# Reordering the tail of the layer-0 schedule so that chunk 2 is finished before chunk 1, with the first FFN units following the same order

A Trainium2 kernel in Tile, reviewed for correctness before it was run.

## The reference

~~~python
import math
import jax, jax.numpy as jnp
from jax import lax
import numpy as np
D_MODEL = 1024
BATCH = 1
SEQ = 1024
DEPTH = 2
DEC_BATCH = 8
DEC_SEQ = 1
PAST_LEN = 8192
PAGE_SIZE = 128
N_EVEN = (DEPTH + 1) // 2
N_ODD = DEPTH // 2
HGRN_WIDTH = D_MODEL // 2
HGRN_EXPAND = 128
HGRN_HEADS = HGRN_WIDTH // HGRN_EXPAND
HGRN_DK = HGRN_EXPAND
HGRN_DV = HGRN_WIDTH // HGRN_HEADS
HGRN_CHUNK = 64
CONF_WIDTH = D_MODEL - HGRN_WIDTH
CONF_KERNEL = 31
SC_WIDTH = D_MODEL
SC_KERNEL = 3
D_FF = 256 * math.ceil(8 * D_MODEL / 3 / 256)
EVEN_IN = 4 * HGRN_WIDTH + 2 * CONF_WIDTH
ALPHA = (2 * DEPTH) ** 0.25
BETA = (8 * DEPTH) ** -0.25
LN_EPS = 1e-5
RMS_EPS = 1e-6
kernel_name = "hgrn2_conformer_shortconv_hybrid_step"
def _layernorm(x, w, b):
    xf = x.astype(jnp.float32)
    mu = jnp.mean(xf, axis=-1, keepdims=True)
    var = jnp.mean(jnp.square(xf - mu), axis=-1, keepdims=True)
    return ((xf - mu) * lax.rsqrt(var + LN_EPS) * w.astype(jnp.float32) + b.astype(jnp.float32)).astype(x.dtype)
def _causal_dwconv(u_ext, w):
    c = u_ext.shape[-1]
    return lax.conv_general_dilated(u_ext, w.astype(u_ext.dtype)[:, None, :], window_strides=(1,), padding='VALID',
                                    dimension_numbers=('NWC', 'WIO', 'NWC'), feature_group_count=c)
def _hgrn2_recurrence(q, k, v, g, s0):
    bsz, t_len, n_h = q.shape[:3]
    L = math.gcd(t_len, HGRN_CHUNK)
    n = t_len // L
    def to_chunks(a):
        return a.reshape(bsz, n, L, n_h, a.shape[-1]).transpose(1, 0, 3, 2, 4)
    tri = jnp.tril(jnp.ones((L, L), dtype=bool))
    def step(S, inp):
        qc, kc, vc, gc = inp
        b = jnp.cumsum(gc, axis=2)
        o = jnp.einsum('bhtk,bhkv->bhtv', qc * jnp.exp(b), S)
        diff = b[:, :, :, None, :] - b[:, :, None, :, :]
        decay = jnp.exp(jnp.where(tri[:, :, None], diff, -jnp.inf))
        scores = jnp.einsum('bhtk,bhsk,bhtsk->bhts', qc, kc, decay)
        o = o + jnp.einsum('bhts,bhsv->bhtv', scores, vc)
        b_last = b[:, :, -1:, :]
        S = jnp.exp(b_last[:, :, 0, :, None]) * S + jnp.einsum('bhsk,bhsv->bhkv', kc * jnp.exp(b_last - b), vc)
        return S, o
    s_final, o = lax.scan(step, s0.astype(jnp.float32), (to_chunks(q), to_chunks(k), to_chunks(v), to_chunks(g)))
    o = o.transpose(1, 0, 3, 2, 4).reshape(bsz, t_len, n_h, v.shape[-1])
    return o, s_final
def _even_mixer(x, s0, conf_buf, w_in, w_out, lb, gnorm_w, dw_w, dw_b, cln_w, cln_b):
    bsz, t_len, _ = x.shape
    f32 = jnp.float32
    p = x @ w_in
    hw = HGRN_WIDTH
    zq = p[..., 0:hw]
    zf = p[..., hw:2 * hw]
    vi = p[..., 2 * hw:3 * hw]
    zg = p[..., 3 * hw:4 * hw]
    ca = p[..., 4 * hw:4 * hw + CONF_WIDTH]
    cg = p[..., 4 * hw + CONF_WIDTH:]
    zf32 = zf.astype(f32)
    lb = lb.astype(f32)
    logf = jnp.logaddexp(jnp.log(lb), jnp.log1p(-lb) + jax.nn.log_sigmoid(zf32))
    kk = (1.0 - lb) * jax.nn.sigmoid(-zf32)
    qq = jax.nn.silu(zq.astype(f32)) * (HGRN_DK ** -0.5)
    shp_k = (bsz, t_len, HGRN_HEADS, HGRN_DK)
    o, s_new = _hgrn2_recurrence(qq.reshape(shp_k), kk.reshape(shp_k),
                                 vi.astype(f32).reshape(bsz, t_len, HGRN_HEADS, HGRN_DV),
                                 logf.reshape(shp_k), s0)
    o = o * lax.rsqrt(jnp.mean(jnp.square(o), axis=-1, keepdims=True) + RMS_EPS) * gnorm_w.astype(f32)
    o = o.reshape(bsz, t_len, HGRN_WIDTH) * jax.nn.silu(zg.astype(f32))
    u = ca * jax.nn.sigmoid(cg)
    u_ext = jnp.concatenate([conf_buf.astype(u.dtype), u], axis=1)
    c = _causal_dwconv(u_ext, dw_w) + dw_b
    c = jax.nn.silu(_layernorm(c, cln_w, cln_b))
    y = jnp.concatenate([o.astype(x.dtype), c.astype(x.dtype)], axis=-1) @ w_out
    return y, s_new.astype(s0.dtype), u_ext[:, -(CONF_KERNEL - 1):].astype(conf_buf.dtype)
def _odd_mixer(x, sc_buf, w_in, conv_w, w_out):
    p = x @ w_in
    bg = p[..., :SC_WIDTH]
    cg = p[..., SC_WIDTH:2 * SC_WIDTH]
    xv = p[..., 2 * SC_WIDTH:]
    z = cg * xv
    z_ext = jnp.concatenate([sc_buf.astype(z.dtype), z], axis=1)
    y = bg * _causal_dwconv(z_ext, conv_w)
    return y @ w_out, z_ext[:, -(SC_KERNEL - 1):].astype(sc_buf.dtype)
def _swiglu(x, w1, w3, w2):
    return (jax.nn.silu(x @ w1) * (x @ w3)) @ w2
def _trunk(x, s_hgrn, s_conf, s_sconv, lbs, w_in_even, w_out_even, hgrn_gnorm_w, conf_dw_w, conf_dw_b,
           conf_ln_w, conf_ln_b, sc_w_in, sc_conv_w, sc_w_out, ffn_w1, ffn_w3, ffn_w2,
           ln_mix_w, ln_mix_b, ln_ffn_w, ln_ffn_b):
    new_h, new_c, new_s = [], [], []
    for l in range(DEPTH):
        if l % 2 == 0:
            e = l // 2
            m, sh, cb = _even_mixer(x, s_hgrn[e], s_conf[e], w_in_even[e], w_out_even[e], lbs[e],
                                    hgrn_gnorm_w[e], conf_dw_w[e], conf_dw_b[e], conf_ln_w[e], conf_ln_b[e])
            new_h.append(sh)
            new_c.append(cb)
        else:
            o = l // 2
            m, sb = _odd_mixer(x, s_sconv[o], sc_w_in[o], sc_conv_w[o], sc_w_out[o])
            new_s.append(sb)
        x = _layernorm(ALPHA * x + m, ln_mix_w[l], ln_mix_b[l])
        x = _layernorm(ALPHA * x + _swiglu(x, ffn_w1[l], ffn_w3[l], ffn_w2[l]), ln_ffn_w[l], ln_ffn_b[l])
    return x, jnp.stack(new_h), jnp.stack(new_c), jnp.stack(new_s)
def setup_inputs(seed: int = 0) -> dict:
    key = jax.random.key(seed)
    ks = jax.random.split(key, 32)
    nrm = lambda k, shp, s: jax.random.normal(k, shp, jnp.float32) * s
    d = D_MODEL
    even_col_scale = jnp.concatenate([
        jnp.ones((2 * HGRN_WIDTH,)), jnp.full((HGRN_WIDTH,), BETA), jnp.ones((HGRN_WIDTH,)),
        jnp.full((CONF_WIDTH,), BETA), jnp.ones((CONF_WIDTH,))]).astype(jnp.float32)
    sc_col_scale = jnp.concatenate([jnp.ones((2 * SC_WIDTH,)), jnp.full((SC_WIDTH,), BETA)]).astype(jnp.float32)
    return {
        "x_prompt": nrm(ks[0], (BATCH, SEQ, d), 1.0),
        "x_sample": nrm(ks[1], (DEC_BATCH, DEC_SEQ, d), 1.0),
        "state_hgrn": nrm(ks[2], (N_EVEN, DEC_BATCH, HGRN_HEADS, HGRN_DK, HGRN_DV), 0.3),
        "state_conf": nrm(ks[3], (N_EVEN, DEC_BATCH, CONF_KERNEL - 1, CONF_WIDTH), 0.5),
        "state_sconv": nrm(ks[4], (N_ODD, DEC_BATCH, SC_KERNEL - 1, SC_WIDTH), 0.5),
        "w_in_even": nrm(ks[5], (N_EVEN, d, EVEN_IN), d ** -0.5) * even_col_scale,
        "w_out_even": nrm(ks[6], (N_EVEN, HGRN_WIDTH + CONF_WIDTH, d), (HGRN_WIDTH + CONF_WIDTH) ** -0.5 * BETA),
        "hgrn_lb_logits": nrm(ks[7], (N_EVEN, HGRN_WIDTH), 0.1),
        "hgrn_gnorm_w": 1.0 + nrm(ks[8], (N_EVEN, HGRN_DV), 0.05),
        "conf_dw_w": nrm(ks[9], (N_EVEN, CONF_KERNEL, CONF_WIDTH), CONF_KERNEL ** -0.5),
        "conf_dw_b": nrm(ks[10], (N_EVEN, CONF_WIDTH), 0.02),
        "conf_ln_w": 1.0 + nrm(ks[11], (N_EVEN, CONF_WIDTH), 0.05),
        "conf_ln_b": nrm(ks[12], (N_EVEN, CONF_WIDTH), 0.02),
        "sc_w_in": nrm(ks[13], (N_ODD, d, 3 * SC_WIDTH), d ** -0.5) * sc_col_scale,
        "sc_conv_w": nrm(ks[14], (N_ODD, SC_KERNEL, SC_WIDTH), SC_KERNEL ** -0.5),
        "sc_w_out": nrm(ks[15], (N_ODD, SC_WIDTH, d), SC_WIDTH ** -0.5 * BETA),
        "ffn_w1": nrm(ks[16], (DEPTH, d, D_FF), d ** -0.5),
        "ffn_w3": nrm(ks[17], (DEPTH, d, D_FF), d ** -0.5 * BETA),
        "ffn_w2": nrm(ks[18], (DEPTH, D_FF, d), D_FF ** -0.5 * BETA),
        "ln_mix_w": 1.0 + nrm(ks[19], (DEPTH, d), 0.05),
        "ln_mix_b": nrm(ks[20], (DEPTH, d), 0.02),
        "ln_ffn_w": 1.0 + nrm(ks[21], (DEPTH, d), 0.05),
        "ln_ffn_b": nrm(ks[22], (DEPTH, d), 0.02),
    }
def reference(x_prompt, x_sample, state_hgrn, state_conf, state_sconv, w_in_even, w_out_even, hgrn_lb_logits,
              hgrn_gnorm_w, conf_dw_w, conf_dw_b, conf_ln_w, conf_ln_b, sc_w_in, sc_conv_w, sc_w_out,
              ffn_w1, ffn_w3, ffn_w2, ln_mix_w, ln_mix_b, ln_ffn_w, ln_ffn_b):
    lbs = jnp.cumsum(jax.nn.softmax(hgrn_lb_logits.astype(jnp.float32), axis=0), axis=0)
    lbs = lbs - lbs[0:1]
    weights = (w_in_even, w_out_even, hgrn_gnorm_w, conf_dw_w, conf_dw_b, conf_ln_w, conf_ln_b,
               sc_w_in, sc_conv_w, sc_w_out, ffn_w1, ffn_w3, ffn_w2, ln_mix_w, ln_mix_b, ln_ffn_w, ln_ffn_b)
    zh = jnp.zeros((N_EVEN, BATCH, HGRN_HEADS, HGRN_DK, HGRN_DV), state_hgrn.dtype)
    zc = jnp.zeros((N_EVEN, BATCH, CONF_KERNEL - 1, CONF_WIDTH), state_conf.dtype)
    zs = jnp.zeros((N_ODD, BATCH, SC_KERNEL - 1, SC_WIDTH), state_sconv.dtype)
    y_prompt, h_p, c_p, s_p = _trunk(x_prompt, zh, zc, zs, lbs, *weights)
    y_sample, h_s, c_s, s_s = _trunk(x_sample, state_hgrn, state_conf, state_sconv, lbs, *weights)
    return (y_prompt, y_sample, h_p, c_p, s_p, h_s, c_s, s_s)
_drawn_inputs = setup_inputs
def setup_inputs(seed=0):
    import zlib
    import numpy as np
    out = dict(_drawn_inputs(seed))
    spreads = {}
    factors = {'hgrn_gnorm_w': 4.875, 'conf_dw_b': 3.933, 'conf_ln_w': 4.021, 'conf_ln_b': 8.0}
    for name, (base, spread) in spreads.items():
        noise = np.random.default_rng([zlib.crc32(name.encode()), seed]).standard_normal(out[name].shape)
        drawn = base * np.exp(spread * noise) if base else spread * noise
        out[name] = __import__('jax').numpy.asarray(drawn.astype(out[name].dtype))
    for name, factor in factors.items():
        out[name] = (out[name] * factor).astype(out[name].dtype)
    return out
~~~

## The kernel before

This version passed the check below.

Parts that the change does not touch are left out, as marked.

~~~python
from contextlib import ExitStack
import numpy as np
import concourse.bass as bass
import concourse.tile as tile
from concourse import mybir
from concourse._compat import with_exitstack
F32 = mybir.dt.float32
F32R = mybir.dt.float32r
U8 = mybir.dt.uint8
AF = mybir.ActivationFunctionType
ALU = mybir.AluOpType
PSUM = bass.MemoryType.PSUM
P = 128
D = 1024
SEQ = 1024
NS = 8
T = SEQ + NS
CH = ((0, 384), (384, 768), (768, 1032))
NK = D // P
DFF = 2816
NF = DFF // P
ALPHA = 4.0 ** 0.25
LN_EPS = 1e-5
RMS_EPS = 1e-6
DK = 128
KW = 31
O_BUFS = 8
W_BUFS = 3
SM_BUFS = 3
H_BUFS = 16
SL_BUFS = 6
R_BUFS = 4
WARM = 16
NFIRST = 3
M1 = 2
HD_BUFS = 12
HB_BUFS = 18
HC_BUFS = 24
TP_BUFS = 4
LATER = 1500
DVE_AFFINE = (0,)
DVE_AFFINE_LAST = (5, 6, 7)
SCRIPT = ("S00 C00 X1 C20 S10 C10 S20 G20 C30 S30 X2 C0b S0b G00 G30 G10 L0 Y0 S1b C1b P0 N0 S2b U U U "
          "U C2b S3b D C3b U U U U G01 D G21 G3b G11 L1 G02 G12 G22 R1 L2 Y1 P1 Y2 R2 N1 P2 N2")
NEARLY = 4 * SCRIPT.count("D")
LEVELS = (1, 2, 4, 8, 16, 32, 64)
V_LNMW, V_LNMB, V_LNFW, V_LNFB = 0, 16, 32, 48
V_DWB, V_CLW, V_CLB, V_GN, V_LB, V_SC, V_DW = 64, 68, 72, 76, 77, 81, 105
NV = V_DW + KW * 4
@with_exitstack
def trunk(ctx: ExitStack, tc: tile.TileContext, xT, win0, wout0, win1, wout1, w1, w3, w2, vecs, sh, scf, ssc,
          masks, eye, yT, hp, cp_o, sp_o, hs, cs_o, ss_o):
    nc = tc.nc
    VE, SC, GP, PE = nc.vector, nc.scalar, nc.gpsimd, nc.tensor
    const = ctx.enter_context(tc.tile_pool(name="const", bufs=1))
    big = ctx.enter_context(tc.tile_pool(name="big", bufs=1))
    lnp = ctx.enter_context(tc.tile_pool(name="lnp", bufs=2))
    wsp = ctx.enter_context(tc.tile_pool(name="wsp", bufs=W_BUFS))
    mmp = ctx.enter_context(tc.tile_pool(name="mmp", bufs=8 - SM_BUFS, space=PSUM))
    smp = ctx.enter_context(tc.tile_pool(name="smp", bufs=SM_BUFS, space=PSUM))
    r0, r2 = (big.tile([P, NK, CH[c][1] - CH[c][0]], F32, name=f"r{c}") for c in (0, 2))
    rc = [r0, None, r2]
    ut = r2.rearrange("p k t -> p (k t)")
    hid = []
    X = [[big.tile([P, 4, 384], F32R, name=f"x{c}{n}") for n in ("ha", "hb", "la", "lb")] for c in (0, 1)]
    x2h = big.tile([P, NK, CH[2][1] - CH[2][0]], F32R, name="x2h")
    x2l = big.tile([P, NK, CH[2][1] - CH[2][0]], F32R, name="x2l")
    def xp(k, c):
        if c == 2:
            return x2h[:, k, :], x2l[:, k, :]
        return X[c][k // 4][:, k % 4, :], X[c][2 + k // 4][:, k % 4, :]
    def load_r(c):
        a, b = CH[c]
        if c == 1:
            rc[1] = big.tile([P, NK, 384], F32, name="r1")
        nc.sync.dma_start(rc[c], xT[:, NK * a:NK * b].rearrange("p (k t) -> p k t", k=NK))
    def load_x(c, n):
        a, b = CH[c]
        src = xT[:, NK * a:NK * b].rearrange("p (k t) -> p k t", k=NK)
        for k in range(0, NK, n):
            if c == 0:
                raw = rc[0][:, k:k + n]
            else:
                raw = wsp.tile([P, NK * P], F32, name="raw", bufs=R_BUFS)
                raw = raw[:, :n * (b - a)].rearrange("p (k t) -> p k t", k=n)
            nc.sync.dma_start(raw, src[:, k:k + n, :])
            for j in range(n):
                split(*xp(k + j, c), raw[:, j])
            yield
    def split(hi, lo, src):
        SC.copy(hi, src)
        VE.tensor_tensor(lo, src, hi.bitcast(F32), ALU.subtract)
    wpools = [wsp]
    def unit_tiles():
        pool = wpools.pop(0)
        wpools.append(pool)
        raw = pool.tile([P, NK * P], F32, name="raw", bufs=R_BUFS if pool is wsp else W_BUFS)
        return raw.rearrange("p (k f) -> p k f", f=P), *(pool.tile([P, NK, P], F32R, name=n, bufs=W_BUFS) for n in ("wh", "wl"))
    def load_unit(src, kt, n=NK):
        raw, wh, wl = unit_tiles()
        src = src.rearrange("p (k f) -> p k f", f=P)
        for k in range(0, kt, n):
            e = min(k + n, kt)
            nc.sync.dma_start(raw[:, k:e], src[:, k:e])
            split(wh[:, k:e], wl[:, k:e], raw[:, k:e])
        return wh, wl, kt
    def mm(unit, c, parts=None):
        wh, wl, kt = unit
        ps = mmp.tile([P, 512], F32, name="mm")[:, :CH[c][1] - CH[c][0]]
        for k in range(kt):
            h, l = (parts or xp)(k, c)
            PE.matmul(ps, wl[:, k, :], h, start=k == 0, stop=False)
            PE.matmul(ps, wh[:, k, :], l, start=False, stop=False)
            PE.matmul(ps, wh[:, k, :], h, start=False, stop=k == kt - 1)
        return ps
    on1k = const.tile([P, P], F32, name="on1k")
    VE.memset(on1k, 1.0 / D)
    warm = smp.tile([P, 512], F32, name="sm")
    for _ in range(WARM):
        PE.matmul(warm[:, :P], on1k, on1k, start=True, stop=True)
    first_x = load_x(0, 2)
    next(first_x)
    first_unit = [load_unit(win0[4], NK, 4)]
    for _ in first_x:
        pass
    vec = const.tile([P, NV], F32, name="vec")
    nc.gpsimd.dma_start(vec, vecs)
    ident = const.tile([P, P], F32, name="ident")
    nc.gpsimd.dma_start(ident, eye)
    layer0 = ctx.enter_context(ExitStack())
    own = layer0.enter_context(tc.tile_pool(name="own", bufs=1))
    mk = own.tile([P, 7, 192], U8, name="mk")
    mkd = own.tile([P, 384], U8, name="mkd")
    mraw = big.tile([P, 8, 64], F32, name="mraw", tag="r1")
    nc.gpsimd.dma_start(mraw, masks)
    on512 = own.tile([P, P], F32, name="on512")
    VE.memset(on512, 1.0 / 512)
    ones = const.tile([P, 1], F32, name="ones")
    VE.memset(ones, 1.0)
    mhalf = const.tile([P, 8], F32, name="mhalf")
    VE.memset(mhalf, -0.5)
    GP.tensor_copy(mk.rearrange("p l (c i) -> p l c i", i=64),
                   mraw[:, 0:7, :].unsqueeze(2).broadcast_to([P, 7, 3, 64]))
    GP.tensor_copy(mkd.rearrange("p (c i) -> p c i", i=P), ident.unsqueeze(1).broadcast_to([P, 3, P]))
    lbl = vec[:, V_LB:V_LB + 4]
    lb = const.tile([P, 4], F32, name="lb")
    oml = const.tile([P, 4], F32, name="oml")
    lbt = const.tile([P, 4], F32, name="lbt")
    VE.tensor_tensor(lb, lbl, lbl, ALU.subtract)
    SC.activation(lbt, lb, AF.Exp)
    VE.reciprocal(lb, lbt)
    VE.tensor_tensor(lbt, lb, lbt, ALU.mult)
    VE.tensor_tensor(lb, lbt, lbt, ALU.subtract)
    VE.tensor_scalar(oml, lb, -1.0, 1.0, ALU.mult, ALU.add)
    def col(i):
        return vec[:, i:i + 1]
    def rsqrt_small(dst, src, scale, eps, n, p=P):
        VE.tensor_scalar(dst, src, scale, eps, ALU.mult, ALU.add)
        GP.tensor_tensor(dst, dst, mhalf[:p, :n], ALU.pow)
    steps = []
    def tick():
        if steps and next(steps[0], steps) is steps:
            steps.pop(0)
    def finish():
        while steps:
            tick()
    def begin(g):
        steps.append(g)
        if len(steps) == 1:
            tick()
    def normalise(pairs, w, onesm, denom, last=False):
        acc = lnp.tile([P, 2, 384], F32, name="acc")
        mu = smp.tile([P, 512], F32, name="sm")[:, :w]
        n = len(pairs) - last
        VE.tensor_tensor(acc[:, :, :w], pairs[0], pairs[1], ALU.add)
        for v2 in pairs[2:n]:
            VE.tensor_tensor(acc[:, :, :w], acc[:, :, :w], v2, ALU.add)
        VE.tensor_tensor(acc[:, 0, :w], acc[:, 0, :w], acc[:, 1, :w], ALU.add)
        PE.matmul(mu, onesm, acc[:, 0, :w], start=True, stop=not last)
        if last:
            VE.tensor_tensor(acc[:, 1, :w], pairs[-1][:, 0], pairs[-1][:, 1], ALU.add)
            PE.matmul(mu, onesm, acc[:, 1, :w], start=False, stop=True)
        yield
        nb = 4 if w == 384 else 3
        bw = w // nb
        st = smp.tile([P, 512], F32, name="sm")
        rs = lnp.tile([P, 4], F32, name="rs")
        acc2 = lnp.tile([P, 2, 384], F32, name="acc")
        for j, v2 in enumerate(pairs):
            VE.tensor_tensor(v2, v2, mu.unsqueeze(1).broadcast_to([P, 2, w]), ALU.subtract)
            if j == 0:
                sq = acc2
            elif last and j == 2:
                sq = lnp.tile([P, 2, 384], F32, name="acc")
            else:
                sq = lnp.tile([P, 2, 384], F32, name="sq", bufs=1)
            SC.square(sq[:, :, :w], v2)
            if j and not last:
                VE.tensor_tensor(acc2[:, :, :w], acc2[:, :, :w], sq[:, :, :w], ALU.add)
            if last or j == len(pairs) - 1:
                z = sq if last else acc2
                VE.tensor_tensor(z[:, 0, :w], z[:, 0, :w], z[:, 1, :w], ALU.add)
                for i in range(nb):
                    k = 4 * i + j if last else i
                    PE.matmul(st[:bw, k:k + 1], z[:, 0, i * bw:(i + 1) * bw], ones, start=True, stop=True)
        var = st[:bw, :nb]
        if last:
            var = rs[:bw, :nb]
            VE.tensor_reduce(var, st[:bw, :4 * nb].rearrange("p (i j) -> p i j", j=4), mybir.AxisListType.X, ALU.add)
        rsqrt_small(rs[:bw, :nb], var, 1.0 / denom, LN_EPS, nb, bw)
        yield
        pb = smp.tile([P, 512], F32, name="sm")[:, :w]
        for i in range(nb):
            PE.matmul(pb[:, i * bw:(i + 1) * bw], rs[:bw, i:i + 1].broadcast_to([bw, P]), ident[:bw, :bw],
                      start=True, stop=True)
        for j, v2 in enumerate(pairs):
            VE.tensor_tensor(v2, v2, pb.unsqueeze(1).broadcast_to([P, 2, w]), ALU.mult)
            if j % 2:
                yield
    def layer_norm(c, wi, bi, out=None):
        a, b = CH[c]
        view = rc[c]
        last = out is not None and c == 2
        yield from normalise([view[:, j:j + 2, :] for j in range(0, NK, 2)], b - a, on1k, D, last)
        for k in range(NK):
            v = view[:, k, :]
            if k in (DVE_AFFINE_LAST if last else DVE_AFFINE):
                VE.tensor_scalar(v, v, col(wi + k), col(bi + k), ALU.mult, ALU.add)
            else:
                SC.activation(v, v, AF.Identity, bias=col(bi + k), scale=col(wi + k))
            if out is None:
                split(*xp(k, c), v)
            elif k % 2:
                nc.sync.dma_start(out[:, NK * a:NK * b].rearrange("p (k t) -> p k t", k=NK)[:, k - 1:k + 1, :],
# ... lines 235 to 275 left out
    with tc.tile_pool(name="hg", bufs=1) as hg, tc.tile_pool(name="hg2", bufs=2) as hg2:
        S_end = hg.tile([P, 4, P], F32, name="S_end")
        sc_bufs = [hg.tile([P, 384], F32, name=f"sc{i}") for i in range(2)]
        for t in sc_bufs:
            VE.memset(t, 0.0)
        uhist = hg.tile([P, 4, 30], F32, name="uhist")
# ... lines 282 to 284 left out
        def hgrn(h, g, f, q, k, v):
            nch = 2 if g == 2 else 3
            W = nch * P
            sc_buf = sc_bufs[h % 2]
            fp, qp, kp = f[:, :W], q[:, :W], k[:, :W]
            ps = smp.tile([P, 512], F32, name="sm")
# ... lines 291 to 295 left out
            tots = hg.tile([P, 384], F32, name="tots")
            tot, off = fp, 0
            for li, hh in enumerate(LEVELS):
                nb = W // (2 * hh)
                ps = smp.tile([P, 512], F32, name="sm")
# ... lines 301 to 320 left out
            Vt = hg.tile([P, 3, P], F32, name="Vt", bufs=2)
            Kt = hg.tile([P, 3, P], F32, name="Kt", bufs=2)
            for src, dst in ((v, Vt), (kp, Kt)):
                ps = smp.tile([P, 512], F32, name="sm")
# ... lines 325 to 327 left out
            Ss = hg.tile([P, 3, P], F32, name="Ss", bufs=2)
            ps = smp.tile([P, 512], F32, name="sm")
# ... lines 330 to 341 left out
            o = hg.tile([P, 384], F32, name="o", bufs=O_BUFS)
            rs = hg2.tile([P, 6], F32, name="hrs")
            po = smp.tile([P, 512], F32, name="sm")
            for c in range(nch):
# ... lines 346 to 350 left out
                osq = hg2.tile([P, P], F32, name="osq")
# ... lines 352 to 358 left out
            if g == 2:
                nc.sync.dma_start(hp[h], S_prev)
                fs, qs, ks, vs = (z[:, W:W + NS] for z in (f, q, k, v))
                ps = smp.tile([P, 512], F32, name="sm")
                PE.transpose(ps[:NS, 0:P], vs, ident)
                PE.transpose(ps[:NS, P:2 * P], ks, ident)
                kv = hg.tile([NS, 2, P], F32, name="kv")
                SC.copy(kv, ps[:NS, 0:2 * P].rearrange("p (a k) -> p a k", k=P))
                po = smp.tile([P, 512], F32, name="sm")
                osm = o[:, W:W + NS]
                for b0 in range(0, NS, 4):
                    bs = slice(b0, b0 + 4)
                    vm = hg.tile([NS, 4, P], F32, name="vm")
                    S0t = hg.tile([P, 4, P], F32, name="S0t")
# ... lines 373 to 377 left out
                    ps = smp.tile([P, 512], F32, name="sm")
# ... lines 379 to 385 left out
                ssq = hg.tile([P, NS], F32, name="ssq")
                SC.square(ssq, po[:, :NS])
                st = smp.tile([P, 512], F32, name="sm")
# ... lines 389 to 393 left out
        def head_units(h, gs):
            tiles = {g: [hg2.tile([P, 384], F32, name=n) for n in ("f", "q", "k", "v")] for g in gs}
# ... lines 396 to 416 left out
        def gate_units(h, gs):
            u = load_unit(win0[12 + h], NK)
            for g in gs:
                w = CH[g][1] - CH[g][0]
                ps = mm(u, g)
                gt = hg2.tile([P, 384], F32, name="ct")[:, :w]
# ... lines 423 to 425 left out
                W = 256 if g == 2 else 384
                pt = smp.tile([P, 512], F32, name="sm")
# ... lines 428 to 432 left out
        def conv(i, gs, u, acc):
            w = sum(CH[g][1] - CH[g][0] for g in gs)
            W = w - NS if 2 in gs else w
# ... lines 436 to 440 left out
            if 2 in gs:
                st = hg.tile([P, NS, 30], F32, name="stc", tag="vm")
                nc.sync.dma_start(st, scf[i])
                nw = hg.tile([P, NS, 30], F32, name="ncs", tag="S0t")
# ... lines 445 to 450 left out
                ts = hg.tile([P, NS], F32, name="tcs")
                VE.tensor_reduce(ts, st, mybir.AxisListType.X, ALU.add)
                VE.tensor_tensor(acc[:, W:W + NS], acc[:, W:W + NS], ts, ALU.add)
        def conv_units(i, gs):
# ... lines 455 to 458 left out
            if (gs, i // 2) not in ctile:
                t = hg.tile([P, 2, w], F32, name=f"cc{len(gs)}", bufs=2)
# ... lines 461 to 482 left out
        def conv_finish(g):
# ... lines 484 to 486 left out
            for i in range(4):
                v = pairs[i // 2][:, i % 2, :]
                sg = hg2.tile([P, 384], F32, name="ct")[:, :w]
# ... lines 490 to 495 left out
        def part(m, c):
            j = m % 4
            if not hid:
                hid.append(big.tile([P, 8, 384], F32R, name="hid", tag="r1"))
# ... lines 500 to 503 left out
        def ct_tile(w):
            return hg2.tile([P, 384], F32, name="ct")[:, :w]
# ... lines 506 to 511 left out
                for g in gs:
                    hgrn(i, g, *tiles[g])
            elif op == "C":
                conv_units(i, gs)
            elif op == "G":
                gate_units(i, gs)
            elif op == "L":
                for _ in conv_finish(g):
                    pass
            elif op == "Y":
                for h in range(4):
                    put_y(h, g, otile[h, g][:, :CH[g][1] - CH[g][0]])
            elif op == "X":
                rest_of_x(g)
            elif op == "R":
                load_r(g)
            elif op == "P":
                out_proj(wout0, gs)
            elif op == "N":
                for _ in layer_norm(g, V_LNMW, V_LNMB):
                    pass
            elif op == "U":
                ffn_up(ct_tile, 0, early, (0,), part, False)
                early += 1
            elif op == "D":
                ffn_down(0, list(range(early - 4, early)), (0,), part, (0,) if early == 4 else ())
    layer0.close()
    ALL = (0, 1, 2)
    (X0HA, X0HB, X0LA, X0LB), (X1HA, X1HB, X1LA, X1LB) = X
    def project(pair, T, uv, out, done):
        raws = []
        for w in (*pair, None, None):
            r = wsp.tile([P, NK * P], F32, name="raw", bufs=R_BUFS).rearrange("p (k f) -> p k f", f=P)
            if w is not None:
                nc.sync.dma_start(r, w.rearrange("p (k f) -> p k f", f=P))
            raws.append(r)
        a, b, sa, sb = raws
        lo, hi = slice(0, 4), slice(4, 8)
        def parts(r, n=NK):
            wh = wsp.tile([P, NK, P], F32R, name="wh")
            wl = wsp.tile([P, NK, P], F32R, name="wl")
            split(wh[:, :n], wl[:, :n], r)
            return [(wh[:, s], wl[:, s]) for s in (lo, hi)]
        def product(w, t):
            ps = mmp.tile([P, 512], F32, name="mm")[:, :384]
            for k in range(4):
                PE.matmul(ps, w[1][:, k], t[0][:, k], start=k == 0, stop=False)
                PE.matmul(ps, w[0][:, k], t[1][:, k], start=False, stop=False)
                PE.matmul(ps, w[0][:, k], t[0][:, k], start=False, stop=k == 3)
            return ps
        def put(i, c, x, y, op):
            o = out(i, c)
            VE.tensor_tensor(o, x, y, op)
            done(i, c, o)
        A11, A12 = parts(a)
        u, v = uv
        p1 = product(A11, (X0HA, X0LA))
        SC.copy(u, p1)
        p2 = product(A12, (X0HB, X0LB))
        put(0, 0, u, p2, ALU.add)
        VE.tensor_tensor(sa[:, hi], a[:, lo], b[:, lo], ALU.add)
        VE.tensor_tensor(sa[:, lo], sa[:, hi], b[:, hi], ALU.add)
        S2, S3 = parts(sa)
        p6 = product(S2, T[2])
        VE.tensor_tensor(u, u, p6, ALU.add)
        p7 = product(S3, T[3])
        VE.tensor_tensor(v, p7, u, ALU.subtract)
        VE.tensor_tensor(sb[:, lo], sa[:, lo], a[:, hi], ALU.add)
        VE.tensor_tensor(sb[:, hi], b[:, lo], b[:, hi], ALU.add)
        S4, S1 = parts(sb)
        p3 = product(S4, (X1HB, X1LB))
        VE.tensor_tensor(u, u, p3, ALU.add)
        p5 = product(S1, (X1HA, X1LA))
        put(1, 1, v, p5, ALU.subtract)
        put(0, 1, u, p5, ALU.add)
        A22, _ = parts(b[:, hi], 4)
        p4 = product(A22, T[4])
        put(1, 0, v, p4, ALU.add)
    def add(tile, hi, lo):
        VE.tensor_tensor(tile, hi.bitcast(F32), lo.bitcast(F32), ALU.add)
    def t2_t3(T):
        for k in (slice(0, 2), slice(2, 4)):
            a, b = (lnp.tile([P, 2, 384], F32, name="acc") for _ in "ab")
            c = lnp.tile([P, 2, 384], F32, name="sq", bufs=1)
            add(a, X1HA[:, k], X1LA[:, k])
            add(b, X1HB[:, k], X1LB[:, k])
            VE.tensor_tensor(c, a, b, ALU.subtract)
            split(T[3][0][:, k], T[3][1][:, k], c)
            c = lnp.tile([P, 2, 384], F32, name="sq", bufs=1)
            add(c, X0HA[:, k], X0LA[:, k])
            VE.tensor_tensor(c, c, a, ALU.subtract)
            VE.scalar_tensor_tensor(b, c, -1.0, b, ALU.mult, ALU.subtract)
            split(T[2][0][:, k], T[2][1][:, k], b)
    def t1_t4(T):
        for k in (slice(0, 2), slice(2, 4)):
            a, b = (lnp.tile([P, 2, 384], F32, name="acc") for _ in "ab")
            c = lnp.tile([P, 2, 384], F32, name="sq", bufs=1)
            add(a, X1HA[:, k], X1LA[:, k])
            add(b, X0HA[:, k], X0LA[:, k])
            VE.tensor_tensor(a, b, a, ALU.subtract)
            split(X1HA[:, k], X1LA[:, k], a)
            add(b, X1HB[:, k], X1LB[:, k])
            VE.scalar_tensor_tensor(b, a, -1.0, b, ALU.mult, ALU.subtract)
            add(c, X0HB[:, k], X0LB[:, k])
            VE.tensor_tensor(c, c, b, ALU.add)
            split(T[4][0][:, k], T[4][1][:, k], c)
    class Swiglu:
        def __init__(self, l):
            self.l, self.parts = l, {}
        def up(self, ms, chunks):
            for m in ms:
                ffn_up(self.tmp, self.l, m, chunks, self.put)
        def norm(self, c, out=None):
            begin(layer_norm(c, V_LNFW + 8 * self.l, V_LNFB + 8 * self.l, out))
        def down(self, ms, chunks, first=()):
            n = len(ms)
            q = NK // n
            for m0 in range(0, NK, q):
                raw, wh, wl = unit_tiles()
                src = w2[self.l, m0:m0 + q][:, :, ms[0] * P:(ms[0] + n) * P].rearrange("q p f -> p q f")
                nc.sync.dma_start(raw.rearrange("p (q n) f -> p q (n f)", q=q), src)
                split(wh, wl, raw)
                for j in range(q):
                    u = wh[:, j * n:(j + 1) * n], wl[:, j * n:(j + 1) * n], n
                    for c in chunks:
                        residual(m0 + j, c, mm(u, c, lambda k, c: self.parts[ms[k], c]), c in first)
                tick()
        def head_pool(self, act):
            def put(m, c):
                t = act.tile([P, 2, 384], F32R, name="hd", bufs=HD_BUFS)[:, :, :CH[c][1] - CH[c][0]]
                self.parts[m, c] = t[:, 0], t[:, 1]
                return self.parts[m, c]
            self.put = put
            self.tmp = lambda w: act.tile([P, 386], F32, name="sl", bufs=SL_BUFS)[:, :w]
        def main_pool(self, act):
            def put(m, c):
                self.parts[m, c] = [act.tile([P, 384], F32R, name="hb", bufs=HB_BUFS)[:, :CH[c][1] - CH[c][0]]
                                    for _ in "hl"]
                return self.parts[m, c]
            self.put = put
            self.tmp = lambda w: act.tile([P, 384], F32, name="hb", bufs=HB_BUFS)[:, :w]
            self.short = lambda: act.tile([P, 384], F32, name="tp", bufs=TP_BUFS)
        def up_g(self, m):
            s = {(i, c): self.tmp(384) for i in (0, 1) for c in (0, 1)}
            def step(w, out, done):
                project((w[self.l, m], w[self.l, m + 1]), self.T, (self.short(), self.short()), out, done)
            step(w1, lambda i, c: s[i, c], lambda i, c, p: SC.activation(s[i, c], p, AF.Silu))
            yield
            def gate(i, c, p):
                VE.tensor_tensor(s[i, c], p, s[i, c], ALU.mult)
                split(*self.put(m + i, c), s[i, c])
            step(w3, lambda i, c: self.short(), gate)
            yield
        def main_g(self, first):
            before = None
            for m in range(first, NF, 2):
                steps = self.up_g(m)
                next(steps)
                if before is not None:
                    self.down((before, before + 1), (0, 1))
                next(steps)
                before = m
            self.down((before, before + 1), (0, 1))
        def tail(self, act, first, out):
            def put(m, c):
                self.parts[m, c] = [act.tile([P, 264], F32R, name="hb", bufs=HC_BUFS) for _ in "hl"]
                return self.parts[m, c]
            self.put = put
            self.tmp = lambda w: act.tile([P, 264], F32, name="hb", bufs=HC_BUFS)
            wpools.append(act)
            for m in range(first, NF, 4):
                ms = list(range(m, min(m + 4, NF)))
                self.up(ms, (2,))
                self.down(ms, (2,))
                if m == first:
                    self.norm(0, out)
                    self.norm(1, out)
            wpools.remove(act)
            finish()
            self.norm(2, out)
            if out is not None:
                finish()
    def t_pair(pool, j):
        return [pool.tile([P, 4, 384], F32R, name=f"t{j}{n}") for n in "hl"]
    F0 = Swiglu(0)
    with tc.tile_pool(name="t0", bufs=1, reuse_waits="tile") as tp:
        F0.T = {j: t_pair(tp, j) for j in (2, 3)}
        with tc.tile_pool(name="head0", bufs=1, reuse_waits="tile") as act:
            F0.head_pool(act)
            ms = list(range(NEARLY, NEARLY + 4))
            for c in ALL:
                F0.up(ms[:NFIRST], (c,))
            F0.up(ms[NFIRST:], ALL)
            F0.down(ms, ALL, (1, 2))
            for m in range(0, NEARLY, 4):
                ms = list(range(m, m + 4))
                F0.up(ms, (1, 2))
                if m == 0:
                    t2_t3(F0.T)
                p = tc.cur_priority
                F0.down(ms, (1, 2))
        with tc.tile_pool(name="main0", bufs=1, reuse_waits="tile") as act:
            F0.T[4] = t_pair(act, 4)
            F0.main_pool(act)
            q = tc.cur_priority
            tc.cur_priority = p
            t1_t4(F0.T)
            tc.cur_priority = q
            F0.main_g(NEARLY + 4)
    with tc.tile_pool(name="tail0", bufs=1, reuse_waits="tile") as act:
        F0.tail(act, NEARLY + 4, None)
    with tc.tile_pool(name="mix", bufs=1, reuse_waits="tile") as act:
        T = {j: t_pair(act, j) for j in (2, 3, 4)}
        stt = act.tile([P, NK, 2, NS], F32, name="stt")
        nc.sync.dma_start(stt, ssc)
        nws = act.tile([P, NK, 2, NS], F32, name="nws")
        SC.copy(nws[:, :, 0, :], stt[:, :, 1, :])
        nwp = act.tile([P, NK, 2], F32, name="nwp")
        zhist = act.tile([P, NK, 2], F32, name="zhist")
        zs = {(i, c): act.tile([P, 2 + CH[c][1] - CH[c][0]], F32, name=f"z{i}{c}") for c in ALL for i in range(NK)}
        def ends(i, c):
            z = zs[i, c]
            if c:
                SC.copy(z[:, 0:2], zhist[:, i, :])
            if c < 2:
                SC.copy(zhist[:, i, :], z[:, 384:386])
        def taps(i, c, y):
            w0, w1_, w2_ = (col(V_SC + 8 * j + i) for j in range(3))
            z = zs[i, c]
            w = CH[c][1] - CH[c][0]
            e = w - NS if c == 2 else w
            VE.tensor_scalar(y, z[:, 2:2 + w], w2_, None, ALU.mult)
            for d, wd in ((1, w1_), (2, w0)):
                lo = d if c == 0 else 0
                VE.scalar_tensor_tensor(y[:, lo:e], z[:, 2 + lo - d:2 + e - d], wd, y[:, lo:e], ALU.mult, ALU.add)
            if c == 2:
                s = y[:, e:w]
                VE.scalar_tensor_tensor(s, stt[:, i, 1, :], w1_, s, ALU.mult, ALU.add)
                VE.scalar_tensor_tensor(s, stt[:, i, 0, :], w0, s, ALU.mult, ALU.add)
                SC.copy(nws[:, i, 1, :], z[:, 2 + e:2 + w])
                SC.copy(nwp[:, i, :], z[:, e:2 + e])
        def two(name, bufs):
            t = lnp.tile([P, 2, 384], F32, name=name, bufs=bufs)
            return t[:, 0], t[:, 1]
        def mix1(i, chunks):
            u = load_unit(win1[8 + i], NK)
            for c in chunks:
                SC.copy(zs[i, c][:, 2:], mm(u, c))
            tick()
            u = load_unit(win1[16 + i], NK)
            ys = {}
            for c in chunks:
                z = zs[i, c]
                VE.tensor_tensor(z[:, 2:], mm(u, c), z[:, 2:], ALU.mult)
                ends(i, c)
                ys[c] = two("acc", 2)[0][:, :CH[c][1] - CH[c][0]]
                taps(i, c, ys[c])
            tick()
            u = load_unit(win1[i], NK)
            for c in chunks:
                VE.tensor_tensor(zs[i, c][:, 2:], mm(u, c), ys[c], ALU.mult)
            tick()
        def mix_g(i):
            def z(m, c):
                return zs[i + m, c][:, 2:]
            project((win1[8 + i], win1[9 + i]), T, two("acc", 2), z, lambda m, c, p: None)
            def gate(m, c, p):
                VE.tensor_tensor(z(m, c), p, z(m, c), ALU.mult)
            project((win1[16 + i], win1[17 + i]), T, two("acc", 2), lambda m, c: two("sq", 1)[0], gate)
            for m in (0, 1):
                for c in (0, 1):
                    ends(i + m, c)
            def last(m, c, p):
                taps(i + m, c, last.y)
                VE.tensor_tensor(z(m, c), p, last.y, ALU.mult)
            def out(m, c):
                o, last.y = two("sq", 1)
                return o
            project((win1[i], win1[1 + i]), T, two("acc", 2), out, last)
        def parts_of(c):
            for k in range(NK):
                split(*xp(k, c), zs[k, c][:, 2:])
        mix1(0, (0, 1))
        t2_t3(T)
        mix1(1, (0, 1))
        finish()
        t1_t4(T)
        for i in range(0, NK, 2):
            if i:
                mix_g(i)
            for j in (i, i + 1):
                mix1(j, (2,))
            if i == NK - 2:
                for c in ALL:
                    parts_of(c)
        nc.sync.dma_start(ss_o, nws)
        nc.sync.dma_start(sp_o, nwp)
    F1 = Swiglu(1)
    with tc.tile_pool(name="t1", bufs=1, reuse_waits="tile") as tp:
        F1.T = {j: t_pair(tp, j) for j in (2, 3)}
        with tc.tile_pool(name="head1", bufs=1, reuse_waits="tile") as act:
            F1.head_pool(act)
            ms = list(range(4))
            for c in ALL:
                out_proj(wout1, (c,))
                finish()
                begin(layer_norm(c, V_LNMW + 8, V_LNMB + 8))
                if c:
                    F1.up(ms[:NFIRST], (c - 1,))
            finish()
            F1.up(ms[:NFIRST], (2,))
            F1.up(ms[NFIRST:], ALL)
            t2_t3(F1.T)
            p = tc.cur_priority
            F1.down(ms, ALL, ALL)
        with tc.tile_pool(name="main1", bufs=1, reuse_waits="tile") as act:
            F1.T[4] = t_pair(act, 4)
            F1.main_pool(act)
            q = tc.cur_priority
            tc.cur_priority = p
            t1_t4(F1.T)
            tc.cur_priority = q
            F1.main_g(4)
    with tc.tile_pool(name="tail1", bufs=1, reuse_waits="tile") as act:
        F1.tail(act, 4, yT)
def _masks():
    m = np.zeros((P, 8, 64), np.float32)
    s = np.arange(P)
    for li, h in enumerate(LEVELS):
        t = np.arange(P).reshape(-1, 2, h)[:, 1, :].reshape(-1)
        ok = (s[:, None] // (2 * h) == t[None, :] // (2 * h)) & (s[:, None] % (2 * h) < h)
        m[:, li, :] = ok
    return m
def _units(w):
    K, N = w.shape
    return np.ascontiguousarray(w.reshape(K // P, P, N // P, P).transpose(2, 1, 0, 3)).reshape(N // P, P, K)
def _cols(v):
    return v.reshape(-1, P).T
def kernel(**inputs):
    import concourse.bacc as bacc
    from concourse.bass_utils import run_bass_kernel_spmd
    I = {k: np.asarray(v) for k, v in inputs.items()}
    x = np.concatenate([I["x_prompt"][0], I["x_sample"][:, 0]], axis=0)
    vecs = np.concatenate([_cols(I[n]) for n in (
        "ln_mix_w", "ln_mix_b", "ln_ffn_w", "ln_ffn_b", "conf_dw_b", "conf_ln_w", "conf_ln_b", "hgrn_gnorm_w",
        "hgrn_lb_logits", "sc_conv_w", "conf_dw_w")], axis=1)
    arrays = {
        "xT": np.concatenate([x[a:b].T.reshape(NK, P, b - a).transpose(1, 0, 2).reshape(P, -1) for a, b in CH], axis=1),
        "win0": _units(I["w_in_even"][0]), "wout0": _units(I["w_out_even"][0]),
        "win1": _units(I["sc_w_in"][0]), "wout1": _units(I["sc_w_out"][0]),
        "w1": np.stack([_units(w) for w in I["ffn_w1"]]), "w3": np.stack([_units(w) for w in I["ffn_w3"]]),
        "w2": np.stack([_units(w) for w in I["ffn_w2"]]),
        "vecs": vecs,
        "sh": I["state_hgrn"][0].transpose(1, 2, 0, 3),
        "scf": I["state_conf"][0].reshape(NS, 30, 4, P).transpose(2, 3, 0, 1),
        "ssc": I["state_sconv"][0].reshape(NS, 2, NK, P).transpose(3, 2, 1, 0),
        "masks": _masks(), "eye": np.eye(P, dtype=np.float32),
    }
    outs = {"yT": (P, NK * T), "hp": (4, P, P), "cp": (4, P, 30), "sp": (P, NK, 2), "hs": (4, P, NS, P),
            "cs": (4, P, NS, 30), "ss": (P, NK, 2, NS)}
    nc = bacc.Bacc("TRN2", target_bir_lowering=False, num_devices=1, dynamic_dma_scratch_size=4096)
    feeds, args = {}, []
    for n, a in arrays.items():
        a = np.ascontiguousarray(a)
        feeds["in_" + n] = a
        args.append(nc.dram_tensor("in_" + n, a.shape, mybir.dt.from_np(a.dtype), kind="ExternalInput").ap())
    for n, s in outs.items():
        args.append(nc.dram_tensor("out_" + n, s, F32, kind="ExternalOutput").ap())
    with tile.TileContext(nc) as tc:
        trunk(tc, *args)
    res = run_bass_kernel_spmd(nc, [feeds], core_ids=[0]).results[0]
    g = {n: np.asarray(res["out_" + n]) for n in outs}
    y = np.concatenate([g["yT"][:, NK * a:NK * b].reshape(P, NK, b - a).transpose(1, 0, 2).reshape(D, b - a)
                        for a, b in CH], axis=1)
    return (
        np.ascontiguousarray(y[:, :SEQ].T)[None],
        np.ascontiguousarray(y[:, SEQ:].T)[:, None],
        g["hp"][None, None],
        np.ascontiguousarray(g["cp"].reshape(512, 30).T)[None, None],
        np.ascontiguousarray(g["sp"].transpose(2, 1, 0).reshape(2, D))[None, None],
        np.ascontiguousarray(g["hs"].transpose(2, 0, 1, 3))[None],
# ... lines 893 to 896 left out
~~~

## The change

The end of `SCRIPT` is rearranged so that the short chunk 2 (264 columns) goes through convolution finish, output projection and layer norm ahead of chunk 1. Its residual reload and norm can then overlap the remaining work on chunk 1. The first three FFN units of the head phase visit the chunks as 0, 2, 1, so that they start on the chunk whose norm is done first. The arithmetic of each step is unchanged.

~~~diff
--- before.py
+++ after.py
@@ -40,9 +40,9 @@
 LATER = 1500
 DVE_AFFINE = (0,)
 DVE_AFFINE_LAST = (5, 6, 7)
 SCRIPT = ("S00 C00 X1 C20 S10 C10 S20 G20 C30 S30 X2 C0b S0b G00 G30 G10 L0 Y0 S1b C1b P0 N0 S2b U U U "
-          "U C2b S3b D C3b U U U U G01 D G21 G3b G11 L1 G02 G12 G22 R1 L2 Y1 P1 Y2 R2 N1 P2 N2")
+          "U C2b S3b D C3b U U U U G01 D G21 G3b G11 L2 G02 G12 G22 Y2 R2 P2 L1 Y1 R1 N2 P1 N1")
 NEARLY = 4 * SCRIPT.count("D")
 LEVELS = (1, 2, 4, 8, 16, 32, 64)
 V_LNMW, V_LNMB, V_LNFW, V_LNFB = 0, 16, 32, 48
 V_DWB, V_CLW, V_CLB, V_GN, V_LB, V_SC, V_DW = 64, 68, 72, 76, 77, 81, 105
@@ -698,9 +698,9 @@
         F0.T = {j: t_pair(tp, j) for j in (2, 3)}
         with tc.tile_pool(name="head0", bufs=1, reuse_waits="tile") as act:
             F0.head_pool(act)
             ms = list(range(NEARLY, NEARLY + 4))
-            for c in ALL:
+            for c in (0, 2, 1):
                 F0.up(ms[:NFIRST], (c,))
             F0.up(ms[NFIRST:], ALL)
             F0.down(ms, ALL, (1, 2))
             for m in range(0, NEARLY, 4):
~~~

## The check

The check is the build for the chip, then a run in the instruction-level simulator with its race detector on. The run must end, and the outputs must be finite and agree with the reference within bounds. The ways it can end:

A. it passes
B. a data race: two accesses to the same memory (SBUF, PSUM or DRAM) that nothing orders, a PSUM bank conflict among them
C. a semaphore race: a wait that different increments can meet, or an increment or clear that is not ordered with a wait and can change what the wait sees
D. deadlock or hang: instructions wait on each other for ever, whether the build finds the cycle, the simulator stops, or the run times out
E. NaN or inf turns up in an output or on the way
F. wrong values: finite, but they differ from the reference by more than the check allows
G. a read of memory that was never written or still holds another tile's data, or an access out of bounds
H. the build refuses the kernel: no space, an operand or instruction that the hardware rules do not allow, or a check of the builder such as low-precision accumulation
I. the chip stops the program with an error

## The review, before the run

The change only moves steps. Tile derives dependencies from program order, so a bad order becomes a wrong dataflow rather than a race. The question for each moved step is which storage it reads and overwrites.

**Slots and tags.**
- `o`: `O_BUFS = 8`, and no `o` is allocated after S3b. Y0 releases the four chunk-0 tiles before S2b and S3b need slots. Safe.
- `cc2`: two tiles hold chunks 1 and 2 together. L1 and L2 read disjoint column ranges, so their order is free.
- `r1` tag: `mraw`, then `hid`, then `r1`. R1 still follows both D steps, and nothing before it reads `rc[1]`. Safe.
- `r2`/`ut`: R2 still follows every C step. The visible part of `conv_finish` works on `pairs`, not on `ut`, so L1 after R2 looks safe.
- PSUM and `lnp` tiles: each N and L runs its generator to the end, so every slot wait points backwards. No deadlock.
- `SCRIPT.count("D")` is still 2, so `NEARLY` is 8.

**FFN order (0, 2, 1).** Three units over three chunks make 9 `hd` tiles, and `F0.up(ms[NFIRST:], ALL)` adds 3, which equals `HD_BUFS = 12`. Parts are keyed by `(m, c)`, and `down` starts only afterwards. N0, N2 and N1 all precede it. Safe.

**Residuals.** R2 precedes P2, R1 precedes P1, and each N follows its own P. Safe.

**The x tiles, least trusted.** `gate_units(h, gs)` loads `win0[12 + h]` and calls `mm(u, g)` with the default `xp`. For g = 2 it reads all eight k-slices of `x2h` and `x2l`, which must still hold the layer input.

The mixer output appears to go into those same tiles. `out_proj` must find eight F32R hi/lo slices per chunk. In layer 1, `parts_of` puts them in `xp`. In layer 0, Y supplies only `h in range(4)`, which leaves slices 4 to 7 to `conv_finish`. Its ending is elided, but no other script step could supply them, and no other F32R tile of that size is visible. `hid` holds FFN parts. So L2 overwrites `x2h[:, 4:8]` and `x2l[:, 4:8]`.

The old script fits this rule exactly:
- L0 follows G20, G00, G30 and G10.
- L1 follows G01, G21, G3b and G11.
- L2 follows G3b, G02, G12 and G22.

The split of G0b, G1b and G2b into separate chunk steps costs extra weight loads. It makes sense if L1 had to wait for its own chunk's gates.

The new script reads `G11 L2 G02 G12 G22 Y2`. Before L2, only G3b of the gate steps has used chunk 2. G02, G12 and G22 then multiply the gate weights by a mixed operand: slices 0 to 3 are still x, and slices 4 to 7 are the normalised, SiLU-activated convolution output. Tile makes the gate matmuls wait for L2's writes, because they come later in the program. Nothing restores x.

Half of the 1024 contraction rows are wrong for 3 of 4 heads over columns 768 to 1031. That covers 256 prompt tokens and all 8 sample tokens. The convolution output is not small, since `conf_ln_w` is scaled by about 4 and `conf_ln_b` by 8. The gate multiplies an `o` scaled by `gnorm` of about 4.9. The error is of the order of the signal and reaches `y_prompt[768:]`, `y_sample` and both short-convolution states. The HGRN and conformer states stay right.

Every value remains finite and every byte read has been written by its own tile, so neither NaN nor a stale-read refusal comes first. L1 is still after all chunk-1 gates, so chunk 1 is sound.

The remaining doubt is whether the elided end of `conv_finish` really writes `xp`.

Chances: A 10%, B 1%, C 1%, D 4%, E 1%, F 79%, G 2%, H 2%, I 0%.

Forecast: F

## The result

The version gave wrong values.

~~~text
output 0 (1, 1024, 1024): relative error 3.921e-01 (under 2e-2 is asked for); farthest at (0, 1018, 342): 2.1874008178710938 for -1.811856746673584
output 1 (8, 1, 1024): relative error 7.470e-01 (under 2e-2 is asked for); farthest at (2, 0, 77): -2.8616721630096436 for 0.22904379665851593
output 2 (1, 1, 4, 128, 128): relative error 1.155e-06 (under 2e-2 is asked for); farthest at (0, 0, 1, 2, 65): -0.9473450779914856 for -0.9473410248756409
output 3 (1, 1, 30, 512): relative error 5.156e-07 (under 2e-2 is asked for); farthest at (0, 0, 15, 228): -0.60418301820755 for -0.6041841506958008
output 4 (1, 1, 2, 1024): relative error 9.481e-01 (under 2e-2 is asked for); farthest at (0, 0, 1, 62): -4.801801681518555 for -1.8717750310897827
output 5 (1, 8, 4, 128, 128): relative error 4.599e-07 (under 2e-2 is asked for); farthest at (0, 2, 0, 97, 112): -0.6055845022201538 for -0.6055864095687866
output 6 (1, 8, 30, 512): relative error 5.038e-08 (under 2e-2 is asked for); farthest at (0, 5, 29, 105): 0.5551410913467407 for 0.5551398992538452
output 7 (1, 8, 2, 1024): relative error 7.077e-01 (under 2e-2 is asked for); farthest at (0, 1, 1, 12): 1.0558675527572632 for -1.9708534479141235
~~~

## Why

**The fault.** The script now runs `G3b G11 L2 G02 G12 G22 Y2`, so `L2` runs before three steps that still need the layer input of chunk 2. The old script ran `G02 G12 G22` first and `L2` only after `R1`.

`gate_units(h, gs)` does `u = load_unit(win0[12 + h], NK)` and `ps = mm(u, g)`. `mm` is called without `parts`, so it takes its moving operand from `xp(k, c)`. For `c == 2` that returns `x2h[:, k, :], x2l[:, k, :]` for all eight `k`.

The mixer output lands in the same tiles, by inference, since the bodies of `put_y` and `out_proj` are not printed either. The output projection contracts over 1024 rows, which is eight slices. `Y` supplies four, through `for h in range(4): put_y(...)`. The other four must come from `conv_finish`, whose end is left out of the listing. That step is therefore inferred.

**Order of events.** `G3b` multiplies head 3's gate weights by a chunk 2 operand that is still intact. `L2` then replaces slices 4 to 7 with the finished convolution output. `G02`, `G12` and `G22` next multiply the gate weights of heads 0, 1 and 2 by a mixture: slices 0 to 3 are input, slices 4 to 7 are convolution output.

Tile takes its dependencies from the order in which the code is traced, so it makes these matmuls wait for `L2`'s writes. Nothing is unordered or unwritten, and every value stays finite. The wrong gates scale `o` for three heads. `Y2` and `P2` carry that into the residual, and `N2` into everything after it.

**How the numbers fit.**
- Outputs 2, 3, 5 and 6 agree to about 1e-6 or better. They are the HGRN and conformer states, which do not depend on the output gate that `gate_units` computes.
- Outputs 0, 1, 4 and 7 are wrong. These are the two `y` results and the short-convolution states of layer 1.
- All the sample tokens lie in chunk 2, and so do the last two prompt tokens that make up output 4. The farthest element of output 0 is token 1018, also in chunk 2.
- If the relative error is a ratio of norms (not stated), a per-token error near 0.75, as in output 1, over 256 of 1024 prompt tokens gives 0.75 × sqrt(256/1024), about 0.37. The report says 0.392. Had chunk 1 been wrong to the same degree, 640 tokens would give about 0.59.

**Repair.** None is shown. The smallest is to move `L2` behind the gates and keep the rest of the new order, not run:

`G11 G02 G12 G22 L2 Y2 R2 P2 L1 Y1 R1 N2 P1 N1`

Every chunk 2 gate product then reads the input before anything replaces it. That removes this fault from the dataflow. Chunk 1 needs no move: `G01 G21 G3b G11` already precede `L1`.

The other edits are not implicated. `for c in (0, 2, 1)` only reorders three FFN units after all three norms. `N2 P1 N1` keeps each norm behind its own projection.

**Not settled.** The write inside `conv_finish` is not printed. The new order also puts `L1` after `R2`, which overwrites `r2`, the storage viewed as `ut`. The printed part of `conv_finish` does not read `ut`, and the size of output 0 speaks against damage to chunk 1. The omitted lines or a run of the repaired script would close that point.

## On a chip

Yes: the same wrong gates would be computed on a chip, because the wrong order is in the program itself and the synchronisation enforces it faithfully. This rests on the code; no chip run is shown.

## The review in hindsight

The forecast was right. The deciding step was to ask what `mm(u, g)` reads when no `parts` is passed, and then to count who fills eight slices for the output projection: "Y supplies only `h in range(4)`, which leaves slices 4 to 7 to `conv_finish`." The elided write was thus inferred from a count and from the other users of `xp`, then tested against the old script, where every `L` follows all gates of its chunk.

The stated reach also held, output by output; the report does not show which tokens of `y_prompt` are wrong. The review said "The HGRN and conformer states stay right" and named `y_prompt`, `y_sample` and the short-convolution states as wrong, which is the split in the report. The doubt about the end of `conv_finish` was stated openly, and the run is consistent with the inference without printing that line.

## What to carry to other kernels

When a change only permutes steps of a schedule, list for each moved step the buffers it overwrites in place, then check that every reader of the old contents still comes earlier. A framework that derives waits from program order will enforce a wrong order without complaint, so neither a race nor a stale-read report need appear. Where the writing code is not at hand, the old order is evidence: a relation that holds for every chunk in the passing version may be a requirement and should be checked before it is broken.
